# A change to a kernel

A Trainium2 kernel in raw Bass. Each change is traced through the code before it is run; then its result is given, and at the end why.

## The inputs

From the reference program:

~~~python
D_MODEL = 2048
BATCH = 1
SEQ = 256
DEPTH = 2
SB_HEADS = 8
SB_HEAD_DIM = 128
SB_WIDTH = SB_HEADS * SB_HEAD_DIM
QUERY_BLOCK = 128
SSM_WIDTH = D_MODEL // 4
SSM_GROUP = 16
SSM_GROUPS = SSM_WIDTH // SSM_GROUP
SSM_STATE = 64
SCAN_CHUNK = 128
DT_MIN = 1e-3
DT_MAX = 1e-1
MEM_TOKENS = 256
MEM_HEADS = 4
MEM_HEAD_DIM = 128
MEM_WIDTH = MEM_HEADS * MEM_HEAD_DIM
N_BRANCHES = 3
IN_WIDTH = 3 * SB_WIDTH + SSM_WIDTH + MEM_WIDTH + N_BRANCHES * D_MODEL
D_FF = ((8 * D_MODEL + 3 * 256 - 1) // (3 * 256)) * 256
DN_ALPHA = (2 * DEPTH) ** 0.25
DN_BETA = (8 * DEPTH) ** -0.25
LN_EPS = 1e-5
kernel_name = "hybrid_sb_s5_mem_deepnorm"
~~~

The reference program's inputs, by name, type and shape:

~~~text
x: float32 [1, 256, 2048]
mem: float32 [1, 256, 2048]
w_in: float32 [2, 2048, 10240]
b_in: float32 [2, 10240]
sb_w_out: float32 [2, 1024, 2048]
ssm_lambda_re: float32 [2, 32, 64]
ssm_lambda_im: float32 [2, 32, 64]
ssm_log_dt: float32 [2, 32]
ssm_b_re: float32 [2, 32, 64, 16]
ssm_b_im: float32 [2, 32, 64, 16]
ssm_c_re: float32 [2, 32, 16, 64]
ssm_c_im: float32 [2, 32, 16, 64]
ssm_d: float32 [2, 512]
ssm_w_glu: float32 [2, 512, 1024]
ssm_w_out: float32 [2, 512, 2048]
mem_w_kv: float32 [2, 2048, 1024]
mem_w_out: float32 [2, 512, 2048]
w_o: float32 [2, 2048, 2048]
ln1_g: float32 [2, 2048]
ln1_b: float32 [2, 2048]
ffn_w_gate_up: float32 [2, 2048, 11264]
ffn_w_down: float32 [2, 5632, 2048]
ln2_g: float32 [2, 2048]
ln2_b: float32 [2, 2048]
~~~

## The kernel

This version passes the check below. Parts that the changes do not touch are left out, as marked.

~~~python
from contextlib import ExitStack
import numpy as np
import concourse.bass as bass
from concourse import mybir
F32 = mybir.dt.float32
F32R = mybir.dt.float32r
BF16 = mybir.dt.bfloat16
I32 = mybir.dt.int32
ACT = mybir.ActivationFunctionType
ALU = mybir.AluOpType
AX_X = mybir.AxisListType.X
P = 128
T = 256
TT = T // P
D = 2048
KD = D // P
# ... lines 17 to 26 left out
SCALE = float(P) ** -0.5
# ... lines 28 to 33 left out
PHASES = {
# ... lines 35 to 59 left out
def filled(ph, l, i, c):
    _, slots, dmas = PHASES[ph]
# ... lines 62 to 66 left out
def reuse_distance(ph, c):
    turns, slots, _ = PHASES[ph]
# ... lines 69 to 71 left out
    before = PHASES[ORDER[ORDER.index(ph) - 1]][1]
# ... lines 73 to 87 left out
def trunk(nc, x, mem, w_in, b_in, sb_w_out, lam_re_d, lam_im_d, log_dt_d, b_re_d, b_im_d, c_re_d,
# ... lines 89 to 91 left out
    with ctx:
        def sb(name, shape, dt=F32, stack=ctx):
            return stack.enter_context(nc.sbuf_tensor(name, shape, dt))
        def sem(name):
            return ctx.enter_context(nc.semaphore(name))
# ... lines 97 to 101 left out
        xs = sb("xs", [P, KD, 2 * T], F32R)
        mT = sb("mT", [P, KD, 2 * T], F32R)
        rows = sb("rows", [P, TT, D])
# ... lines 105 to 156 left out
        mem_rows = sb("mem_rows", [P, TT, D], stack=region)
# ... lines 158 to 179 left out
        diag = sb("diag", [P, TT, P], stack=region)
        region.close()
        region = ExitStack()
        xf = sb("xf", [P, 4, T], stack=region)
# ... lines 184 to 189 left out
        ident = sb("ident", [P, P])
# ... lines 191 to 198 left out
        st = sb("st", [P, TT, 4, 6])
        mv = sb("mv", [P, TT, 2])
        rv = sb("rv", [P, 5, TT])
# ... lines 202 to 204 left out
        bank = [banks[:, b, :] for b in range(8)]
        BU, Z, S, VO, Y = (bank[2], bank[3], bank[4], bank[6]), bank[4], bank[5], bank[6], bank[7]
        U_BANK = ((6, 7, 4, 5), (4, 5, 6, 7))
        raw_full = [sem(f"raw_full{s}") for s in range(RAWS)]
        hi_ready, lo_ready, half_done = sem("hi_ready"), sem("lo_ready"), sem("half_done")
        first_out, tile_out, rows_out = sem("first_out"), sem("tile_out"), sem("rows_out")
        odd_step, dt_step, c_out = sem("odd_step"), sem("dt_step"), sem("c_out")
        ssm_T, ssm_out = sem("ssm_T"), sem("ssm_out")
        x_in, mem_in = [sem(f"x_in{q}") for q in range(4)], [sem(f"mem_in{q}") for q in range(2)]
        par_in, ssm_in = sem("par_in"), sem("ssm_in")
        masks, consts = sem("masks"), sem("consts")
        par_T, par_out = sem("par_T"), sem("par_out")
        init_T, init_hi, init_lo = sem("init_T"), sem("init_hi"), sem("init_lo")
        setup = sem("setup")
        tab_T, tab_out = sem("tab_T"), sem("tab_out")
        tab_saved = [sem(f"tab_saved{q}") for q in range(5)]
        memT_saved, memT_full = sem("memT_saved"), sem("memT_full")
        tab_b_full, tab_c_full, du_done = sem("tab_b_full"), sem("tab_c_full"), sem("du_done")
        pw_ready, pads = sem("pw_ready"), sem("pads")
        bar_first, bar_rest, blk_out = sem("bar_first"), sem("bar_rest"), sem("blk_out")
        bc_in = [sem(f"bc{l}_in") for l in range(DEPTH)]
        bu_done, bu_copied, ks_step, y_done = sem("bu_done"), sem("bu_copied"), sem("ks_step"), sem("y_done")
        gelu_step, gelu_act = sem("gelu_step"), sem("gelu_act")
        z_done, soft_act, sp_step, tri_done, w_ready = (sem("z_done"), sem("soft_act"), sem("sp_step"),
                                                        sem("tri_done"), sem("w_ready"))
        vt_done, v_copied, attn_done = sem("vt_done"), sem("v_copied"), sem("attn_done")
        s_done, sm_step, p_exp = sem("s_done"), sem("sm_step"), sem("p_exp")
        pt_done, pt_copied, o_hi, o_lo = sem("pt_done"), sem("pt_copied"), sem("o_hi"), sem("o_lo")
        glu_th, glu_m, glu_hi, glu_lo = sem("glu_th"), sem("glu_m"), sem("glu_hi"), sem("glu_lo")
# ... lines 234 to 239 stand in the diff
        ffn_th, ffn_step, ffn_hi, ffn_lo = sem("ffn_th"), sem("ffn_step"), sem("ffn_hi"), sem("ffn_lo")
        gb_in, stored = sem("gb_in"), sem("stored")
        dve_affine, diag_ready = sem("dve_affine"), sem("diag_ready")
        pe_affine, act_affine = sem("pe_affine"), sem("act_affine")
        def bias_col(l, tile):
            return par[:, l, bass.ds(tile, 1)]
        def glu_pair(t):
            return (bran[:, 2, :], part[:]) if t % 2 else (bran[:, 0, :], bran[:, 1, :])
        def norm_cols(l, which, k):
            if which == 0:
                return par[:, l, 80 + k:81 + k], par[:, l, 96 + k:97 + k]
            return par[:, 2, 32 * l + k:32 * l + k + 1], par[:, 2, 32 * l + 16 + k:32 * l + 17 + k]
        def sums_no(ph, l, i, k):
            return i * (SUMS_FF if ph == "FF" else 2) + (l * SUMS_LAYER + (SUMS_WO if ph == "FF" else 0) + k)
        def next_chunk(ph, l, i, c):
            if c + 1 < len(PHASES[ph][1]):
                return ph, l, i, c + 1
            if PHASES[ph][0] > 1:
                return ph, l, i + 1, 0
            return ORDER[ORDER.index(ph) + 1], l, 0, 0
        MAGIC = 12582912.0
        def V(k):
            return sc[:, k, :]
        def chain(eng, done, spare):
            step = [0]
            def link(ins):
                step[0] += 1
                ins.then_inc(done, 1)
                eng.wait_ge(done, step[0])
# ... lines 269 to 291 left out
        PE_PIECES = [(0, 0, 4), (0, 1, 5), (0, 2, 6), (0, 3, 7), (1, 0, 0), (1, 1, 1)]
        DVE_PIECES = [(1, 2), (1, 3)]
        def piece(t, m, c):
            return t[:, m, 512 * c:512 * c + 512]
        block = ctx.enter_context(nc.Block())
        @block.sync
        def _(sp):
            for j, d in enumerate((lam_re_d, lam_im_d)):
# ... lines 300 to 302 left out
            def load_x(q):
                sp.dma_start(rows[:, :, 512 * q:512 * q + 512],
# ... lines 305 to 319 left out
            def two_columns(a, b, k0):
                def pieces(r):
                    rr = r.rearrange("p (k n) -> p k n", n=256)
                    return [(rr[:, :, j * P:(j + 1) * P],
                             w.rearrange("(k p) n -> p k n", p=P)[:, k0:k0 + 8, col:col + P])
                            for j, (w, col) in enumerate((a, b))]
                return pieces
            def load_ssm(l):
                for j, d in enumerate((b_re_d, b_im_d)):
                    sp.dma_start(b_nat[:, j, 16 * l:16 * l + 16, :],
                                 d[l].rearrange("(j g) p c -> (g p) j c", g=2)).then_inc(bc_in[l], 16)
                for j, d in enumerate((c_re_d, c_im_d)):
                    sp.dma_start(c_nat[:, j, 4 * l:4 * l + 4, :],
                                 d[l].rearrange("(q g) c p -> (g c) q p", g=8)).then_inc(bc_in[l], 16)
            for l in range(DEPTH):
# ... lines 335 to 351 left out
                def branch_turn(ph, i, t):
# ... lines 353 to 357 left out
                    for c, (src, col) in enumerate(cols):
# ... lines 359 to 397 left out
                def load_norm(v, part):
                    sp.wait_ge(resid_done, 4 * v + 2 * part)
                    for j, gb in enumerate(((ln1_g, ln1_b), (ln2_g, ln2_b))[v % 2]):
                        sp.dma_start(gbh[:, j, :], bass.AP(tensor=gb[v // 2].tensor,
                                                           offset=gb[v // 2].offset + 1024 * part,
                                                           ap=[[0, P], [1, 1024]])).then_inc(gbh_in, 16)
                if l:
                    sp.wait_ge(glu_lo, 4 * l + 4)
                    load_norm(2 * l - 1, 0)
                for i in range(2):
                    for c in range(8):
                        if l and i == 0 and c == 6:
                            load_norm(2 * l - 1, 1)
                        if i == 1 and c == 3:
                            load_norm(2 * l, 0)
                        load("WO", l, i, c, block_rows(w_o[l], slice(2 * c, 2 * c + 2), 1024 * i))
                def ffn_loads(i, first=False):
                    for c in range(8):
                        load("FF", l, i, c, column_pair(w_gu[l], i * 512 + (D_FF * ((c // 2) % 2) + 256 * (c // 4)),
                                                        8 * (c % 2)))
                    if first:
                        load_norm(2 * l, 1)
                    for c in range(4):
                        load("FF", l, i, 8 + c, block_rows(w_down[l], bass.ds(i * 4 + 2 * (c % 2), 2),
                                                           1024 * (c // 2)))
                ffn_loads(0, True)
                with sp.Fori(1, 10) as i:
                    ffn_loads(i)
                ffn_loads(10)
            sp.wait_ge(lo_ready, 2 * CH_ALL + HALF_CREDIT)
# ... lines 428 to 439 stand in the diff
            pool.memset(ident[:], 0.0).then_inc(masks, 1)
            pool.memset(ntri[:], -1.0).then_inc(masks, 1)
            pool.memset(nones[:], -1.0).then_inc(masks, 1)
            pool.memset(nbig[:], -1e30).then_inc(masks, 1)
            pool.iota(oddi[:], pattern=[[0, 1]], base=0, channel_multiplier=1).then_inc(masks, 1)
            pool.wait_ge(masks, 5)
            pool.affine_select(out=ident[:], in_=ident[:], compare_op=ALU.not_equal, fill=1.0, base=0,
                               pattern=[[-1, P]], channel_multiplier=1).then_inc(masks, 1)
            pool.affine_select(out=ntri[:], in_=ntri[:], compare_op=ALU.is_ge, fill=0.0, base=0,
                               pattern=[[-1, P]], channel_multiplier=1).then_inc(masks, 1)
            pool.affine_select(out=nbig[:], in_=nbig[:], compare_op=ALU.is_ge, fill=0.0, base=0,
                               pattern=[[-1, P]], channel_multiplier=1).then_inc(masks, 1)
            link, ts, tt, stt, exp, count = chain(pool, setup, 0)
            pool.wait_ge(ssm_in, 48)
            link(pool.tensor_copy(ssm_nat[0:GROUPS, 2, :].rearrange("p (g s) -> p g s", g=2),
                                  dt_nat[0:GROUPS, :].rearrange("p (g s) -> p g s", s=1)
                                  .broadcast_to([GROUPS, 2, STATE])))
            link(pool.memset(b_blk[:].rearrange("p a q c -> p (a q c)"), 0.0))
            pool.wait_ge(dt_step, ANGLE_STEPS)
            tt(V(9), V(5), V(5), ALU.mult)
            ts(V(10), V(9), -1.9515295891e-4, 8.3321608736e-3, ALU.mult, ALU.add)
            tt(V(10), V(10), V(9), ALU.mult)
            stt(V(10), V(10), -1.6666654611e-1, V(9), ALU.add, ALU.mult)
            stt(V(10), V(10), 1.0, V(5), ALU.add, ALU.mult)
            ts(V(11), V(9), 2.443315711809948e-5, -1.388731625493765e-3, ALU.mult, ALU.add)
            tt(V(11), V(11), V(9), ALU.mult)
            stt(V(11), V(11), 4.166664568298827e-2, V(9), ALU.add, ALU.mult)
            stt(V(11), V(11), -0.5, V(9), ALU.add, ALU.mult)
            ts(V(11), V(11), 1.0, None, ALU.add)
# ... lines 469 to 519 left out
            for dst, (src, f) in enumerate(((0, f_re), (1, f_im), (1, f_re), (0, f_im))):
# ... lines 521 to 544 left out
        def _(act):
# ... lines 546 to 566 left out
            def first_half(ph, l, i, k, src, ready, bias=None, scale=1.0):
# ... lines 568 to 570 left out
                if bias is None:
                    ins = act.activation(tmp[:, k % 2, :], src[:, 0:T], ACT.Copy, scale=scale)
                else:
                    ins = act.activation(tmp[:, k % 2, :], src[:, 0:T], ACT.Identity, bias=bias, scale=scale)
# ... lines 575 to 578 left out
            act.activation(ident_r[:], ident[:], ACT.Copy).then_inc(consts, 1)
            act.activation(ident_b[:], ident[:], ACT.Copy).then_inc(consts, 1)
# ... lines 581 to 599 left out
            for k in range(2 * KD):
                dst = xs if k < KD else mT
# ... lines 602 to 611 left out
            def c_blocks(q0, q1):
# ... lines 613 to 616 left out
                for r in range(2):
                    for g2 in range(2):
                        which = 2 * r + (1 - g2)
                        act.activation(c_blk[:, r, q0:q1, 64 * g2:64 * g2 + 64], c_nat[:, r, q0:q1], ACT.Identity,
                                       bias=0.0, scale=odd[:, which:which + 1]).then_inc(c_out, 1)
            def b_blocks(j0, j1):
                act.wait_ge(setup, 2)
                if j0 == 0:
                    act.wait_ge(bar_first, 6)
                else:
                    act.wait_ge(bar_rest, 6)
                for r in range(2):
                    for g2 in range(2):
                        v = b_blk[64 * g2:64 * g2 + 64, r].rearrange("p q (j c) -> p (q j) c", c=32)
                        act.activation(v[:, j0:j1, GC * g2:GC * g2 + GC], b_bar[64 * g2:64 * g2 + 64, 2 * r, j0:j1],
                                       ACT.Copy).then_inc(blk_out, 1)
            c_blocks(0, 1)
            act.wait_ge(init_lo, 2 * KD)
            act.dma_start(memT_save, mT[:].rearrange("p k t -> p (k t)").bitcast(F32)).then_inc(memT_saved, 16)
            def load_tables(n, a, full):
                act.dma_start(tab[:, 2 * a:2 * a + 2].rearrange("p a c -> p (a c)"),
                              tab_save.rearrange("q p c -> p q c")[:, bass.ds(n, 1), 2 * a * P:(2 * a + 2) * P]
                              ).then_inc(full, 16)
            def norm(l, which):
                v = 2 * l + which
                ph, i, c = ("U", 0, 0) if which else ("FF", 0, 0)
                def centre(q):
                    y = rows[:, 1, CENTRES[q]:CENTRES[q + 1]]
                    if q == 0:
                        act.wait_ge(ln_step, LN_STEPS * (v + 1))
                    act.activation(y, y, ACT.Identity, bias=rv[:, 4, 1:2], scale=rv[:, 1, 1:2]).then_inc(norm_act, 1)
                def affine(k):
                    g, b = norm_cols(l, which, k)
                    act.wait_ge(ln_T, 16 * v + k + 1)
                    if k >= 4:
# ... lines 652 to 657 stand in the diff
                    else:
                        act.wait_ge(aff_dve, 8 * v + k // 2 + 1)
                    act.activation(xs[:, k, 0:T], xf[:, k % 4, :], ACT.Copy).then_inc(xs_hi, 1)
                split_next(ph, l + which, i, c)
                if which:
                    for h in range(2):
                        hi_half("U", l + 1, 0, 2, h)
# ... lines 665 to 671 stand in the diff
                        hi_part(k)
                    hi_part(k + 1)
                    if k in (2, 4):
                        centre(2 + k // 2)
                    if k in (10, 14) and not which:
                        hi_half("FF", l, 0, 2, (k - 10) // 4)
                    if which:
                        for j in NORM_SPLITS.get(k, ()):
                            if j < 8:
                                hi_half("U", l + 1, 0, j // 2, j % 2)
                            else:
                                branch_half(l + 1, j % 2)
            for l in range(DEPTH):
                for k, col in enumerate((None, None, bias_col(l, 24), bias_col(l, 28))):
                    first_half("U", l, 0, k, bank[U_BANK[l][k]], done("U", l, 0, 1 if l and k < 2 else 3), col)
                    if l == 0 and k == 1:
                        b_blocks(0, 4)
                def table(q):
                    act.wait_ge(tab_T, q + 1)
                    if q == 0:
                        act.activation(tab[:].rearrange("p a c -> p (a c)"), bank[2][:, :], ACT.Copy).then_inc(tab_out, 1)
                        return
                    s = (q - 1) % 5
                    if q > 5:
                        act.wait_ge(tab_saved[s], 16)
                    act.activation(stage[:, s, :], bank[2 + q % 2][:, :], ACT.Copy).then_inc(tab_out, 1)
                    act.wait_ge(tab_out, q + 1)
                    act.dma_start(tab_save[q], stage[:, s, :]).then_inc(tab_saved[s], 16)
                def branch_turn(ph, i, turn, first=False):
                    n = turn + 4 * l
# ... lines 702 to 704 left out
                    def tile(c, bias_tile=None, scale=1.0, bias=None):
                        if bias is None and bias_tile is not None:
                            bias = bias_col(l, bias_tile)
                        first_half(ph, l, i, c, bank[c % 2], done(ph, l, i, c), bias, scale)
# ... lines 709 to 714 left out
                    def softplus(e):
# ... lines 716 to 719 left out
                        act.activation(soft[:], soft[:], ACT.Exp, scale=-1.0).then_inc(soft_act, 1)
                        act.wait_ge(soft_act, n * 6 + (3 * e + 2))
                        act.activation(soft[:], soft[:], ACT.Ln, bias=1.0).then_inc(soft_act, 1)
# ... lines 723 to 744 left out
                    tile(0, scale=SCALE, bias=qb_s[:, l, bass.ds(turn * 2, 1)])
# ... lines 746 to 749 left out
                    act.activation(gel_y[:], u_f[:], ACT.Identity, bias=0.0, scale=bias_col(l, turn + 112)
# ... lines 751 to 754 left out
                    for t in range(TT):
                        act.wait_ge(sm_step, n * 5 + 7)
                        act.wait_ge(pt_done, n + 1)
                        act.activation(prob[:, t, :], S[:, t * T:(t + 1) * T], ACT.Exp, bias=sm[:, 2 + t:3 + t],
                                       scale=SCALE, accum_out=sm[:, 4 + t:5 + t]).then_inc(p_exp, 1)
# ... lines 760 to 764 left out
                    for t in range(TT):
                        act.activation(prob[:, t, :], prob[:, t, :], ACT.Copy, scale=sm[:, 6 + t:7 + t]
# ... lines 767 to 782 left out
                    tile(3, scale=SCALE, bias=qb_s[:, l, bass.ds(turn * 2 + 1, 1)])
# ... lines 784 to 826 left out
                    act.activation(gel_t[:], gel_t[:], ACT.Tanh, scale=0.7978845608028654).then_inc(gelu_act, 1)
                    act.wait_ge(gelu_step, n * 5 + 9)
                    act.activation(gT[:, bass.ds(turn, 1), 0:T], gel_t[:], ACT.Copy, scale=0.5).then_inc(gelu_act, 1)
# ... lines 830 to 836 left out
                def gate_tanh(b, ph, i, k):
                    act.wait_ge(tile_out, tile_no(ph, l, i, k) + (1 + TILE_CREDIT))
                    act.activation(gate[:, b, :], gate[:, b, :], ACT.Tanh, scale=0.5).then_inc(gate_th, 1)
# ... lines 840 to 845 left out
                def glu_tanh(t):
                    gated = glu_pair(t)[1]
                    act.wait_ge(tile_out, tile_no("GLU", l, 0, 2 * t + 4) + 1 + TILE_CREDIT)
                    act.activation(gated, gated, ACT.Tanh, scale=0.5).then_inc(glu_th, 1)
                def glu_high(t):
                    act.wait_ge(glu_m, 4 * l + t + 1)
                    act.activation(ssmT[:, t, 0:T], glu_pair(t)[0], ACT.Copy, scale=0.5).then_inc(glu_hi, 1)
# ... lines 853 to 866 left out
                for k in range(3):
                    first_half("GLU", l, 0, 11 + k, bank[1 + k], done("GLU", l, 0, 5, 0 if k == 0 else 1), scale=0.5)
                with act.Fori(0, 15) as i:
                    for b, c, k in GATES:
# ... lines 871 to 873 left out
                        if b == 0:
                            split_next("G", l, i, 1)
                            for k in range(3):
                                first_half("G", l, i, 1 + k, bank[1 + k], done("G", l, i, 1, 0 if k == 0 else 1),
                                           scale=0.5)
# ... lines 879 to 886 left out
                def ffn_turn(i, first, last):
                    n = i + 11 * l
                    for c in range(12):
                        if last and c == 11:
                            if not last_l:
                                for h in range(2):
                                    hi_half("U", l + 1, 0, 0, h)
                        elif c in (2, 4, 6, 8):
                            hi_half("FF", l, i, c + 1, 1)
                        elif not (first and c < 2):
                            split_next("FF", l, i, c)
                        if c < 8 and c % 2:
                            q, a = c // 2, c // 4
                            hi_half("FF", l, i, c + 2, 0)
                            act.wait_ge(half_done, done("FF", l, i, c))
                            act.wait_ge(tile_out, tile_no("FF", l, i, q) + 1)
                            act.activation(pt[:, q % 2], banks[:, PAIR_BANK[q]:PAIR_BANK[q] + 2, 0:T], ACT.Copy
                                           ).then_inc(first_out, 1)
                            if q % 2 == 0:
                                act.wait_ge(tile_out, tile_no("FF", l, i, q) + (1 + TILE_CREDIT))
                                act.activation(th[:], gg[:], ACT.Tanh, scale=0.5).then_inc(ffn_th, 1)
                            else:
                                act.wait_ge(ffn_step, n * 4 + (2 * a + 2 + 2))
                                act.activation(hT[:, 2 * a:2 * a + 2, 0:T], hh[:], ACT.Copy).then_inc(ffn_hi, 1)
                ffn_turn(0, True, False)
                with act.Fori(1, 10) as i:
                    ffn_turn(i, False, False)
                ffn_turn(10, False, True)
                if not last_l:
                    norm(l, 1)
            act.wait_ge(ln_step, LN_STEPS * 2 * DEPTH - 1)
            for m in range(TT):
                act.activation(diag[:, m, :], ident[:], ACT.Copy, scale=rv[:, 1, m:m + 1]).then_inc(diag_ready, 1)
# ... lines 920 to 925 stand in the diff
            dve.sem_inc(lo_ready, HALF_CREDIT)
            dve.sem_inc(tile_out, TILE_CREDIT)
            for s, v in ((y_done, 4), (bu_copied, 2), (ks_step, 1), (gelu_step, 5), (sp_step, 2), (tri_done, 1),
                         (attn_done, 3), (w_ready, 1), (v_copied, 1), (vt_done, 3), (z_done, 1), (s_done, 1),
                         (pt_copied, 1), (sm_step, 5), (pt_done, 1), (o_lo, 1), (merge_step, 5), (merge_lo, 1),
                         (ffn_step, 2), (ffn_lo, 1)):
                dve.sem_inc(s, v)
            dve.wait_ge(masks, 8)
            dve.tensor_scalar(oddi[:], oddi[:], 4, 1, ALU.logical_shift_right, ALU.bitwise_and).then_inc(odd_step, 1)
            dve.wait_ge(odd_step, 1)
            dve.tensor_copy(odd[:, 0:1], oddi[:]).then_inc(odd_step, 1)
            dve.wait_ge(odd_step, 2)
            dve.tensor_scalar(odd[:, 1:2], odd[:, 0:1], -1.0, 1.0, ALU.mult, ALU.add).then_inc(odd_step, 1)
            dve.wait_ge(odd_step, 3)
            dve.tensor_scalar(odd[:, 2:4], odd[:, 0:2], -1.0, None, ALU.mult).then_inc(odd_step, 1)
            def lo_half(slot, s, h, gh):
                dve.wait_ge(hi_ready, gh + 1)
                dve.tensor_tensor(lo[:, s, :], raw[:, slot, h * HALF:(h + 1) * HALF], hi[:, s, :].bitcast(F32),
                                  ALU.subtract).then_inc(lo_ready, 1)
            def split_next(ph, l, i, c):
                nxt = next_chunk(ph, l, i, c)
                slot = PHASES[nxt[0]][1][nxt[3]]
                for h in range(2):
                    lo_half(slot, hl_slot(ph, c + 1, h), h, chunk_no(ph, l, i, c) * 2 + (2 + h))
            def take(ph, l, i, k, src, dst, scale=1.0):
                t = tile_no(ph, l, i, k)
                dve.wait_ge(first_out, t + 1)
                dve.scalar_tensor_tensor(out=dst, in0=src[:, T:2 * T], scalar=scale, in1=tmp[:, k % 2, :],
                                         op0=ALU.mult, op1=ALU.add).then_inc(tile_out, 1)
            link, ts, tt, stt, exp, count = chain(dve, dt_step, 1)
# ... lines 956 to 982 left out
            for k in range(2 * KD):
                dst = xs if k < KD else mT
# ... lines 985 to 1003 left out
            def norm(l, which):
                v = 2 * l + which
# ... lines 1006 to 1011 left out
                if which and l < DEPTH - 1:
                    weight_half(l + 1, 2)
                dve.wait_ge(stats_done, 8 * v + 8)
                for m in range(TT):
# ... lines 1016 to 1027 left out
                lnk(dve.scalar_tensor_tensor(out=r, in0=t, scalar=5.0, in1=r, op0=ALU.add, op1=ALU.mult))
                if v == 2 * DEPTH - 1:
                    def scaled(m, c):
                        y = piece(rows, m, c)
                        dve.scalar_tensor_tensor(out=y, in0=y, scalar=mv[:, m, 0:1], in1=piece(raw, 0, c),
                                                 op0=ALU.subtract, op1=ALU.mult).then_inc(dve_affine, 1)
                    dve.wait_ge(gb_in, 32)
                    for j, (m, c, _) in enumerate(PE_PIECES):
                        scaled(m, c)
                    for j, (m, c) in enumerate(DVE_PIECES):
                        scaled(m, c)
                        dve.wait_ge(dve_affine, len(PE_PIECES) + 2 * j + 1)
                        y = piece(rows, m, c)
                        dve.scalar_tensor_tensor(out=y, in0=y, scalar=rv[:, 1, m:m + 1], in1=piece(raw, 1, c),
                                                 op0=ALU.mult, op1=ALU.add).then_inc(dve_affine, 1)
                    return
                lnk(dve.scalar_tensor_tensor(out=rv[:, 4, :], in0=mv[:, :, 0], scalar=-1.0, in1=r, op0=ALU.mult,
                                             op1=ALU.mult))
                assert k[0] == LN_STEPS
                ph, i, c = ("U", 0, 0) if which else ("FF", 0, 0)
                nxt = next_chunk(ph, l + which, i, c)
                def centre(q):
                    y = rows[:, 0, CENTRES[q]:CENTRES[q + 1]]
                    dve.tensor_scalar(y, y, mv[:, 0, 0:1], rv[:, 1, 0:1], ALU.subtract, ALU.mult).then_inc(norm_done, 1)
                def affine(k):
                    g, b = norm_cols(l, which, k)
                    dve.wait_ge(ln_T, 16 * v + k + 1)
                    if k >= 4:
                        dve.wait_ge(xs_lo, 16 * v + k - 3)
                    dve.tensor_scalar(xf[:, k % 4, :], bank[k % 4][:, 0:T], g, b, ALU.mult, ALU.add
                                      ).then_inc(aff_dve, 1)
                def lo_part(k):
                    dve.wait_ge(xs_hi, 16 * v + k + 1)
                    dve.tensor_tensor(xs[:, k, T:2 * T], xf[:, k % 4, :], xs[:, k, 0:T].bitcast(F32), ALU.subtract
                                      ).then_inc(xs_lo, 1)
                def split(h):
                    if h == 0:
                        dve.wait_ge(lo_ready, chunk_no(ph, l + which, i, c) * 2 + (2 + HALF_CREDIT))
                    lo_half(PHASES[nxt[0]][1][nxt[3]], hl_slot(ph, c + 1, h), h,
                            chunk_no(ph, l + which, i, c) * 2 + (2 + h))
                if which:
                    weight_half(l + 1, 3)
                def second_pair(h):
                    lo_half(PHASES["FF"][1][2], hl_slot("FF", 2, h), h, chunk_no("FF", l, 0, 2) * 2 + h)
                centre(0)
                centre(1)
                affine(0)
                if which:
                    weight_half(l + 1, 4)
                centre(2)
                for k in range(2, KD, 2):
                    affine(k)
                    lo_part(k - 2)
                    lo_part(k - 1)
                    if k < 6:
                        centre(2 + k // 2)
                    if k == 4 and not which:
                        split(0)
                    if k == 8 and not which:
                        split(1)
                    if k == 12 and not which:
                        second_pair(0)
                    if which and k % 4 == 0:
                        weight_half(l + 1, 4 + k // 4)
                    if which and k == 14:
# ... lines 1093 to 1095 left out
                if which:
# ... lines 1097 to 1099 left out
            def residual(v, q):
                y = rows[:, :, 512 * q:512 * q + 512]
# ... lines 1102 to 1104 left out
                dve.scalar_tensor_tensor(out=y, in0=y, scalar=ALPHA,
                                         in1=gbh[:, 0:1, c:c + 512].broadcast_to([P, TT, 512]), op0=ALU.mult,
                                         op1=ALU.mult).then_inc(resid_step, 1)
                dve.wait_ge(resid_step, 4 * v + q + 1)
                dve.scalar_tensor_tensor(out=y, in0=gbh[:, 1:2, c:c + 512].broadcast_to([P, TT, 512]), scalar=ALPHA,
                                         in1=y, op0=ALU.mult, op1=ALU.add).then_inc(resid_done, 1)
            def add_rows(m, n, src, ready, stats=(), scale=1.0):
                y = rows[:, m, n:n + 512 * src.shape[1]]
                y2 = y.rearrange("p (a c) -> p a c", c=512)
                dve.wait_ge(*ready)
                if scale == 1.0:
                    dve.tensor_tensor(y2, y2, src, ALU.add).then_inc(rows_out, 1)
                else:
                    dve.scalar_tensor_tensor(out=y2, in0=y2, scalar=scale, in1=src, op0=ALU.mult, op1=ALU.add
# ... lines 1119 to 1121 left out
            def row_stats(m, n, count, before):
                dve.wait_ge(rows_out, before + 1)
                for j in range(count):
                    dve.bn_stats(st[:, m, n // 512 + j, :], rows[:, m, n + 512 * j:n + 512 * j + 512]
                                 ).then_inc(stats_done, 1)
            def last_sums(ph, l, i, c, base, scale=1.0):
                for m in range(TT):
                    for j in range(2):
# ... lines 1130 to 1132 left out
                        add_rows(m, 1024 + 512 * j, banks[:, base + k:base + k + 1, :], ready,
                                 (sums_no(ph, l, i if ph == "FF" else 0, 2 + k),), scale)
            for l in range(DEPTH):
# ... lines 1136 to 1140 left out
                for k, dst in enumerate((vm_f, km_f, u_f, qm_f)):
# ... lines 1142 to 1144 left out
                def branch_turn(ph, i, turn, first=False):
# ... lines 1146 to 1149 left out
                    def tile(c, dst, scale=1.0):
                        take(ph, l, i, c, bank[c % 2], dst[:], scale)
                    def scan_states(pair, first, last_):
                        def steps(e):
# ... lines 1154 to 1156 left out
                            def sums(which, back):
                                return blocks[:, e, which, :, 32 - back:32 + T // 4 - back]
# ... lines 1159 to 1190 left out
                    def out_lo(k, src, dst, hi_part):
                        dve.wait_ge(o_hi, n * 3 + (k + 1))
                        dve.tensor_tensor(dst, src[:, T:2 * T], hi_part.bitcast(F32), ALU.subtract).then_inc(o_lo, 1)
# ... lines 1194 to 1353 left out
                for i in range(2):
# ... lines 1355 to 1361 left out
                    if i == 0:
                        for m in range(TT):
# ... lines 1364 to 1370 left out
                def ffn_turn(i, first, last):
# ... lines 1372 to 1374 left out
                    for c in range(12):
# ... lines 1376 to 1383 left out
                        if last and c == 9:
                            row = [(m, 0, banks[:, 4 + 2 * m:6 + 2 * m, :],
                                    (half_done, chunk_no("FF", l, i, 9) * 2 + (2 + HALF_CREDIT))) for m in range(TT)]
# ... lines 1387 to 1390 left out
                            for m in range(TT):
# ... lines 1392 to 1414 left out
                        elif c in (9, 11):
# ... lines 1416 to 1420 left out
                            elif not last:
                                for m in range(TT):
# ... lines 1423 to 1431 left out
        def _(pe):
# ... lines 1433 to 1462 left out
            def block_half(ph, l, i, c, h, src, k, base, first, last):
                s = hl_slot(ph, c, h)
                pe.wait_ge(lo_ready, chunk_no(ph, l, i, c) * 2 + (h + 1 + HALF_CREDIT))
                for m in range(TT):
# ... lines 1467 to 1469 left out
            def block_tail(ph, l, i, c, src, k, base, first):
                pe.wait_ge(lo_ready, chunk_no(ph, l, i, c) * 2 + (2 + HALF_CREDIT))
                for m in range(TT):
# ... lines 1473 to 1485 left out
            for a in range(3):
                ins = pe.transpose(bank[7][:, 32 * a:32 * a + 32], ssm_nat[0:GROUPS, a, :], ident[0:GROUPS, 0:GROUPS])
            ins.then_inc(ssm_T, 1)
            def early_turn(k):
                src = rows if k < KD else mem_rows
# ... lines 1491 to 1496 left out
                for m in range(TT):
                    ins = pe.transpose(bank[k % 4][:, m * P:(m + 1) * P],
                                       src[:, m, (k % KD) * P:(k % KD + 1) * P], ident[:])
                ins.then_inc(init_T, 1)
            for k in range(4):
                early_turn(k)
            for k in range(2 * KD):
                if k + 4 < 2 * KD:
                    early_turn(k + 4)
                pe.wait_ge(init_lo, k + 1)
                if k == KD:
                    pe.wait_ge(par_out, 2)
                kk = k % KD
                pair_k("U", 0, 0, k // 8, kk, 4 if k < KD else 6, kk == KD - 1, xs if k < KD else mT)
                if k == 11:
                    pe.wait_ge(par_in, 16 * 12)
                    pe.wait_ge(ssm_out, 1)
                    for a, n in ((0, 116), (1, 116), (2, 64)):
                        ins = pe.transpose(bank[7][:, a * P:a * P + n], par_nat[0:n, a, :], ident[0:n, 0:n])
                    ins.then_inc(par_T, 1)
            pe.wait_ge(consts, 2)
            def norm(l, which, step):
                v = 2 * l + which
                def turn(k):
                    ready = 1 if k == 0 else 2 + k // 4
                    pe.wait_ge(norm_done, 5 * v + ready)
                    pe.wait_ge(norm_act, 5 * v + ready)
                    if k >= 4:
                        if k % 2:
                            pe.wait_ge(aff_act, 8 * v + (k - 4) // 2 + 1)
                        else:
                            pe.wait_ge(aff_dve, 8 * v + (k - 4) // 2 + 1)
                    for m in range(TT):
# ... lines 1530 to 1535 stand in the diff
                            for k2 in range(4):
                                turn(k2)
                        pair_k("U", l + 1, 0, k // 8, k, 4, k == KD - 1, mT)
                else:
                    for k in range(4):
                        turn(k)
                for k in range(KD):
                    if k + 4 < KD and (k or which):
                        turn(k + 4)
                    pe.wait_ge(xs_lo, 16 * v + k + 1)
                    step(k)
                    if k == 0 and not which:
                        turn(4)
            for l in range(DEPTH):
                if l:
                    def first_state(k):
                        pair_k("U", l, 0, 2 + k // 8, k, 6, k == KD - 1, xs)
                    pe.wait_ge(memT_full, 16 * l)
                    norm(l - 1, 1, first_state)
                def table(q):
                    if q == 0:
                        pe.wait_ge(blk_out, 4)
                        pe.wait_ge(c_out, 4)
                    else:
                        pe.wait_ge(tab_out, q - 1)
                        pe.wait_ge(blk_out, 8)
                        pe.wait_ge(c_out, 8)
                    for r in range(4):
                        src = (b_blk, c_blk)[r // 2][:, r % 2, q, :]
                        ins = pe.transpose(bank[2 + q % 2][:, r * P:(r + 1) * P], src, ident[:])
                    ins.then_inc(tab_T, 1)
                def branch_turn(ph, i, turn, first=False):
# ... lines 1568 to 1615 left out
                    def v_turn(k, src, o):
                        pe.wait_ge(v_copied, n * 3 + (k + 1))
                        for t in range(2):
                            ins = pe.transpose(o[:, t * P:(t + 1) * P], src[:, t * P:(t + 1) * P], ident[:])
# ... lines 1620 to 1632 left out
                    half(0, xs, 0)
                    first_table(0)
                    if first:
                        half(0, xs, 1)
# ... lines 1637 to 1641 left out
                    if not first:
                        half(0, xs, 1)
                    got(-1)
                    for t in range(TT):
# ... lines 1646 to 1648 left out
                    gemm(1, xs)
                    gemm(2, xs)
# ... lines 1651 to 1656 left out
                    for mt in range(2):
                        for t in range(TT):
                            ins = pe.transpose(S[:, mt * T + t * P:mt * T + (t + 1) * P],
                                               prob[:, t, mt * P:(mt + 1) * P], ident[:])
                    ins.then_inc(pt_done, 1)
                    half(3, xs, 0)
                    first_table(3)
                    first_table(4)
                    half(3, xs, 1)
# ... lines 1666 to 1670 left out
                    half(4, xs, 0)
                    first_table(7)
                    half(4, xs, 1)
# ... lines 1674 to 1676 left out
                    gemm(5, xs)
# ... lines 1678 to 1683 left out
                    if last:
                        pe.wait_ge(tile_out, tile_no("GLU", l, 0, 0) + 1)
                        for h in range(2):
                            product("GLU", l, 0, 0, h, bank[0], xs, 8 * h, h == 0, h == 1)
# ... lines 1688 to 1693 left out
                    if last:
                        pe.wait_ge(tile_out, tile_no("GLU", l, 0, 1) + 1)
                        for h in range(2):
                            product("GLU", l, 0, 1, h, bank[1], xs, 8 * h, h == 0, h == 1)
# ... lines 1698 to 1700 left out
                    if last:
                        pe.wait_ge(tile_out, tile_no("GLU", l, 0, 0) + 1 + TILE_CREDIT)
                        product("GLU", l, 0, 2, 0, bank[0], xs, 0, True, False)
                    else:
                        gemm(8, xs)
                        half(9, xs, 0)
                    if last:
                        product("GLU", l, 0, 2, 1, bank[0], xs, 8, False, True)
# ... lines 1709 to 1711 left out
                    if not last:
                        half(9, xs, 1)
# ... lines 1714 to 1765 left out
                with pe.Fori(0, 15) as i:
                    def gate_product(c, k):
                        pe.wait_ge(tile_out, tile_no("G", l, i, k) - 1)
                        for h in range(2):
                            product("G", l, i, c, h, bank[k], xs, 8 * h, h == 0, h == 1)
                    gate_product(0, 0)
                    branch_products("G", i, 1, 1)
                    gate_product(2, 4)
                    gate_product(3, 5)
                for i in range(2):
                    pe.wait_ge(tile_out, tile_no("G", l, 14, (3, 5)[i]) + 1 + TILE_CREDIT)
                    for c in range(8):
                        if i and c == 7:
                            block_tail("WO", l, i, c, mT, 2 * c, 4, False)
                        else:
                            for h in range(2):
                                k = 2 * c + h
                                if i == 0:
                                    pe.wait_ge(merge_lo, 16 * l + k + 2)
                                block_half("WO", l, i, c, h, mT, k, 4 * i, k == 0, k == KD - 1)
                def ffn_pair(i, q):
                    for k in range(KD):
                        pair_k("FF", l, i, 2 * q + k // 8, k, PAIR_BANK[q], k == KD - 1, xs)
                def ffn_down(i, last):
                    n = i + 11 * l
                    for nn in range(2):
                        for k in range(4):
                            if nn == 0:
                                pe.wait_ge(ffn_lo, n * 2 + (k // 2 + 2))
                            if last and nn and k == 2:
                                block_tail("FF", l, i, 11, hT, 2, 0, False)
                            elif not (last and nn and k == 3):
                                block_half("FF", l, i, 8 + 2 * nn + k // 2, k % 2, hT, k, (4, 0)[nn], k == 0, k == 3)
                def freed(i, q):
                    pe.wait_ge(rows_out, sums_no("FF", l, i, 0) - (4 - (0, 1, 2, 3)[q] - 1))
                def first_pair(k):
                    if k == 0:
# ... lines 1803 to 1809 stand in the diff
                    ffn_pair(0, q)
                ffn_down(0, False)
                def ffn_turn(i, last):
                    for q in range(4):
                        freed(i, q)
                        ffn_pair(i, q)
                    ffn_down(i, last)
                with pe.Fori(1, 10) as i:
                    ffn_turn(i, False)
                ffn_turn(10, True)
            pe.wait_ge(gb_in, 32)
            at = sums_no("FF", DEPTH - 1, 10, 0)
            for j, (m, c, b) in enumerate(PE_PIECES):
                pe.wait_ge(rows_out, at + (2 if b >= 4 else 3 + b))
                pe.matmul(bank[b], ident[:], piece(raw, 1, c), start=True, stop=False)
            for j, (m, c, b) in enumerate(PE_PIECES):
                pe.wait_ge(diag_ready, m + 1)
                pe.wait_ge(dve_affine, j + 1)
                pe.matmul(bank[b], diag[:, m, :], piece(rows, m, c), start=False, stop=True).then_inc(pe_affine, 1)
def hl_slot(ph, c, h):
    return (2 * c + h) % HLS
ANGLE_STEPS = 25
DT_STEPS = 39
F_STEPS = 52
SETUP_STEPS = 97
_INS = ["x", "mem", "w_in", "b_in", "sb_w_out", "ssm_lambda_re", "ssm_lambda_im", "ssm_log_dt", "ssm_b_re",
        "ssm_b_im", "ssm_c_re", "ssm_c_im", "ssm_d", "ssm_w_glu", "ssm_w_out", "mem_w_kv", "mem_w_out", "w_o",
        "ln1_g", "ln1_b", "ffn_w_gate_up", "ffn_w_down", "ln2_g", "ln2_b"]
def kernel(**inputs):
    import concourse.bacc as bacc
# ... lines 1840 to 1850 left out
~~~

## The check

Each version is built for the chip and then run in the instruction-level simulator with its race detector on. The run must end, and the outputs must be finite and agree with the reference within bounds. A version can fail by a data race, a semaphore race, a deadlock, NaN or inf, wrong values, a read of memory that it has not written, or a refusal by the build. The simulator fills memory that was never written with NaN and refuses most reads of bytes that still belong to an earlier tile. The race detector takes semaphore waits and drains, with what follows from them, as order. Queue order serves between TensorE's matmuls and transposes, except in the row-tile case below; on another engine it does not order a compute instruction's write after an earlier compute instruction's read, whatever the distance. It also counts as data races, when nothing orders them, two engines on one PSUM bank and 32-partition quadrant, reads included; two matmuls from different row tiles of one tiling mode into one bank and quadrant; and two Pool instructions in which different Q7 cores both read or both write the same 16 partitions, the cores being counted from each operand's start partition. A wait on an engine's compute instruction covers its earlier compute instructions. Most reads of SBUF or PSUM bytes last written under another tensor's name are refused, padding included.

## Change 1, to the kernel above

~~~diff
--- before.py
+++ after.py
@@ -234,6 +234,7 @@
         gate_th, merge_step, merge_hi, merge_lo = (sem("gate_th"), sem("merge_step"), sem("merge_hi"),
                                                    sem("merge_lo"))
         stats_done, ln_step, norm_done, ln_T = sem("stats_done"), sem("ln_step"), sem("norm_done"), sem("ln_T")
+        ln_T_first = sem("ln_T_first")
         aff_dve, aff_act, xs_hi, xs_lo = sem("aff_dve"), sem("aff_act"), sem("xs_hi"), sem("xs_lo")
         norm_act, sum_tail = sem("norm_act"), sem("sum_tail")
         gbh_in, resid_step, resid_done = sem("gbh_in"), sem("resid_step"), sem("resid_done")
@@ -428,12 +429,19 @@
             for j, v in enumerate((ln2_g[DEPTH - 1], ln2_b[DEPTH - 1])):
                 sp.dma_start(raw[:, j, :], bass.AP(tensor=v.tensor, offset=v.offset, ap=[[0, P], [1, D]])
                              ).then_inc(gb_in, 16)
-            for j, (m, c, _) in enumerate(PE_PIECES):
+            def store_copied(j):
+                m, c, _ = PE_PIECES[j]
                 sp.wait_ge(act_affine, j + 1)
                 sp.dma_start(out[0, m * P:(m + 1) * P, 512 * c:512 * c + 512], piece(rows, m, c)).then_inc(stored, 16)
-            for j, (m, c) in enumerate(DVE_PIECES):
+            def store_formed(j):
+                m, c = DVE_PIECES[j]
                 sp.wait_ge(dve_affine, len(PE_PIECES) + 2 * j + 2)
                 sp.dma_start(out[0, m * P:(m + 1) * P, 512 * c:512 * c + 512], piece(rows, m, c)).then_inc(stored, 16)
+            for j in range(len(PE_PIECES) - 2):
+                store_copied(j)
+            store_formed(0)
+            store_copied(len(PE_PIECES) - 2)
+            store_formed(1)
             sp.wait_ge(stored, 16 * TT * 4)
         @block.gpsimd
         def _(pool):
@@ -652,6 +660,10 @@
                         act.wait_ge(xs_lo, 16 * v + k - 3)
                     act.activation(xf[:, k % 4, :], bank[k % 4][:, 0:T], ACT.Identity, bias=b, scale=g
                                    ).then_inc(aff_act, 1)
+                def hi_first():
+                    g, b = norm_cols(l, which, 0)
+                    act.wait_ge(ln_T_first, l + 1)
+                    act.activation(xs[:, 0, 0:T], bank[6][:, 0:T], ACT.Identity, bias=b, scale=g).then_inc(xs_hi, 1)
                 def hi_part(k):
                     if k % 2:
                         act.wait_ge(aff_act, 8 * v + k // 2 + 1)
@@ -665,7 +677,10 @@
                 centre(0)
                 centre(1)
                 centre(2)
-                hi_part(0)
+                if which:
+                    hi_part(0)
+                else:
+                    hi_first()
                 for k in range(0, KD, 2):
                     affine(k + 1)
                     if k:
@@ -920,6 +935,9 @@
             for j, (m, c, b) in enumerate(PE_PIECES):
                 act.wait_ge(pe_affine, j + 1)
                 act.activation(piece(rows, m, c), bank[b], ACT.Copy).then_inc(act_affine, 1)
+            m, c, _ = PE_PIECES[-1]
+            act.wait_ge(act_affine, len(PE_PIECES))
+            act.dma_start(out[0, m * P:(m + 1) * P, 512 * c:512 * c + 512], piece(rows, m, c)).then_inc(stored, 16)
         @block.vector
         def _(dve):
             dve.sem_inc(half_done, HALF_CREDIT)
@@ -1530,6 +1548,10 @@
                         ins = pe.transpose(bank[k % 4][:, m * P:(m + 1) * P],
                                            rows[:, m, k * P:(k + 1) * P], ident[:])
                     ins.then_inc(ln_T, 1)
+                    if k == 0 and not which:
+                        for m in range(TT):
+                            ins = pe.transpose(bank[6][:, m * P:(m + 1) * P], rows[:, m, 0:P], ident[:])
+                        ins.then_inc(ln_T_first, 1)
                 if which:
                     for k in range(KD):
                         if k == 14:
@@ -1803,7 +1825,7 @@
                         pe.wait_ge(rows_out, sums_no("FF", l, 0, 0))
                     pair_k("FF", l, 0, k // 8, k, PAIR_BANK[0], k == KD - 1, xs)
                 pe.wait_ge(rows_out, sums_no("WO", l, 1, 0))
-                for k in range(24):
+                for k in range(20):
                     pe.matmul(bank[0], ident_r[:], xs[:, k % KD, :], start=True, stop=True)
                 norm(l, 0, first_pair)
                 for q in range(1, 4):
~~~

### Trace

1. The hunks, in order.
- New semaphore `ln_T_first`.
- Sync: the final stores become `store_copied(0..3)`, `store_formed(0)`, `store_copied(4)`, `store_formed(1)`. Piece 5 leaves this queue. Touches `act_affine`, `dve_affine`, `stored`, `rows`, `out`.
- ScalarE: new `hi_first`, reads `bank[6][:, 0:T]`, writes `xs[:, 0, 0:T]`, increments `xs_hi`.
- ScalarE: `hi_first()` replaces `hi_part(0)` when `which` is 0.
- ScalarE: a DMA of `piece(rows, 1, 1)` to `out`, after `act_affine >= 6`.
- TensorE: two extra transposes of `rows[:, m, 0:P]` into `bank[6]` in `turn(0)` of the first norm, incrementing `ln_T_first`.
- TensorE: filler matmuls into `bank[0]` go from 24 to 20.

2. Do the final stores still add up? Sync issues 4 + 1 + 1 + 1 = 7 DMAs and ScalarE one. That is 8 × 16 = 128, equal to `16 * TT * 4`. The pieces are (0,0) to (0,3), (1,2), (1,0), (1,3) and (1,1), so each block of `out` is written once. Sync waits on `act_affine` 1 to 4, `dve_affine` 8, `act_affine` 5, `dve_affine` 10. No producer waits on `stored`, so the new order closes no cycle. The only wait is for the full 128, which needs every increment from both queues. The ScalarE DMA follows `act.wait_ge(act_affine, len(PE_PIECES))`, which covers its own sixth copy.

3. Counts of `ln_T_first` and `xs_hi`. `norm(l, 0, first_pair)` runs once per layer outside any `Fori`, and `turn(0)` is called once, from `for k in range(4)`. The semaphore reaches 1 at l = 0 and 2 at l = 1, matching `l + 1`. `hi_first` adds one to `xs_hi` as `hi_part(0)` did, so `lo_part(0)` still waits for 1 at v = 0 and 33 at v = 2. The extra transposes follow the `norm_done` and `norm_act` waits of `turn(0)`, and ScalarE runs `centre(0)` before `hi_first`. No deadlock arises here.

4. Is `bank[6]` free when the transposes write it? At i = 1 the WO products use `4 * i` = 4 as base, so banks 4 to 7, and VectorE reads them in `add_rows`. The transposes come after `pe.wait_ge(norm_done, 5 * v + 1)`. VectorE's `centre(0)` is issued after `dve.wait_ge(stats_done, 8 * v + 8)` and after those sums, and a wait on an engine's compute instruction covers its earlier compute instructions. The reads of bank 6 are therefore complete before the write.

5. Who writes `bank[6]` next, and is `hi_first`'s read finished by then? Every `step(k)` follows `pe.wait_ge(xs_lo, 16 * v + k + 1)`. At k = 0, `xs_lo` comes from `lo_part(0)`, which waits for `xs_hi >= 16v + 1`, the increment of `hi_first`. Whatever `PAIR_BANK` holds, every `pair_k` and `ffn_down` write follows that. Turns 1 to 3 write banks 1 to 3 only. VectorE's `affine(0)` reads bank 0 while ScalarE reads bank 6, so no bank is shared.

6. Do the extra transposes race with writes to `rows`? They read columns 0 to 127, the same bytes `turn(0)` reads, but they complete after the `ln_T` increment for k = 0. The later writer is `residual(v, 0)` on columns 0 to 511, which span turns 0 to 3. An order after `ln_T >= 16v + 4`, or through `affine(2)` and later, covers the extra pair, since the Trainium skill, "TensorE: Matmul & The Clock Gate", states that matmuls start and end in program order. The waits at the head of `residual` are left out.

7. What waits go away with `hi_part(0)`? It carried `act.wait_ge(aff_dve, 8 * v + 1)`.
- The read of `xf[:, 0, :]` goes away with it. VectorE's `lo_part(0)` reads that slot after its own `affine(0)` write. Before the change the order ran `affine(0)` → `aff_dve` → `hi_part(0)` → `xs_hi` → `lo_part(0)`.
- After the change, `lo_part(0)` waits on `xs_hi >= 16v + 1`, and `hi_first` waits only on `ln_T_first`. Neither depends on `aff_dve`.

8. Does any other wait order VectorE's write of `xf[:, 0, :]` before its read? The VectorE sequence for `which` = 0, v = 0:
- `centre(0)`, `centre(1)`;
- `affine(0)`: waits `ln_T >= 1`, writes `xf[:, 0, :]`, increments `aff_dve` to 1;
- `centre(2)`: no wait;
- `affine(2)`: waits `ln_T >= 3`, writes `xf[:, 2, :]`;
- `lo_part(0)`: waits `xs_hi >= 1`, reads `xf[:, 0, :]`.

`ln_T >= 3` comes from `turn(2)`, with `ready = 2 + 2 // 4` = 2. That means `norm_done >= 2`, the increment of `centre(1)`, which stands before `affine(0)`. The `aff_dve` wait in `turn` applies only for `k >= 4`. `norm_act >= 2` comes from ScalarE's `centre(1)`, which stands behind the `ln_step` wait of `centre(0)`.

`xs_hi >= 1` follows from `ln_T_first`, from `norm_done >= 1`, and from ScalarE's three `centre` calls. None of these follows `affine(0)`. No wait or drain links the write to the read. At v = 2 the numbers shift to `ln_T >= 35`, `norm_done >= 12` and `xs_hi >= 33`, and the gap is the same.

9. Does queue order on VectorE close it? The Trainium skill, "VectorE: DVE Perf Modes", warns that the per-op drain does not make a same-engine read-after-write safe, and that the vendor's compiler asks for a semaphore there. It also reports that one intervening op removed the stale read in the measured cases, and two ops stand between here. The numbers on the chip would then likely be right. The check, however, takes semaphore waits and drains as order, and grants queue order to TensorE. The kernel's `chain` helper and the `dve.wait_ge(resid_step, ...)` line place a wait on such pairs. The pair `affine(0)` write and `lo_part(0)` read of `xf[:, 0, :]` has no such edge, on any schedule.

10. The write of `xs[:, 0, 0:T]` against earlier readers. TensorE's gate products and the filler matmuls read `xs`. They precede the extra transposes in TensorE's queue, so `ln_T_first` covers them. VectorE's earlier reads of `xs` precede `centre(0)`, which `norm_done` covers.

11. Legality and values. An `ACT.Identity` with pointer `bias` and `scale` from PSUM matches `affine`, and a ScalarE write into the F32R `xs` matches `hi_part`; both operand kinds are allowed for ScalarE. The low part is `xf` minus the stored high part, so the sum equals `xf` even if the ScalarE rounding differs. The fp32 transposes fill 256 columns of one bank. The filler matmuls use `start=True, stop=True`, carry no increment, and `turn(0)` overwrites their result. Twenty in place of 24 changes only timing.

12. Weighing. The stores, the semaphore counts and `bank[6]` each close on a quoted wait. One edge is lost: `hi_part(0)` was the only link from VectorE's `affine(0)` to `lo_part(0)`. It is missing on every schedule and is first met in the first norm of layer 0. The remaining doubt is whether the detector accepts a same-engine read three instructions after the write. The forecast is a data race on `xf[:, 0, :]`.

Verdict before the run: it fails with a data race (chance of passing: 30 in 100).

### Result

The version failed with a data race.

~~~text
RaceCondition: Single-core race (core 0)
READ(xf) without proper synchronization with prior op WRITE(xf) which is DVE instruction #1125, but this READ is only synchronized with DVE instructions through #1124.
Prior Instruction I-5925 : DVE TensorScalarPtr wait:S[ln_T]>=1 out=[dt.float32@xf_set:[[1024, 128], [1, 256]]] in=[dt.float32@banks_set:[[4096, 128], [1, 256]], dt.float32@par_set+80:[[384, 128], [1, 1]], dt.float32@par_set+96:[[384, 128], [1, 1]]] op0=AluOpType.mult reverse0=False op1=AluOpType.add reverse1=False apply_transpose=False is_tensor_scalar_addr=False is_scalar_tensor_tensor=False is_tensor_tensor_scan=False negate_second_output=False  update:S[aff_dve]++1
Current Instruction I-5930 : DVE TensorTensor wait:S[xs_hi]>=1 out=[dt.float32r@xs_set+256:[[8192, 128], [1, 256]]] in=[dt.float32@xf_set:[[1024, 128], [1, 256]], dt.float32@xs_set:[[8192, 128], [1, 256]]] op=AluOpType.subtract  update:S[xs_lo]++1
~~~

## Trying a fix

Steps 7 and 8 found this fault. The write is `affine(0)` into `xf[:, 0, :]`, DVE #1125, updating `aff_dve`; the read is `lo_part(0)`, whose `S[xs_hi]>=1` comes from `hi_first`, and the read is synchronized with DVE only through #1124. A repair needs a wait on `aff_dve` before that read.

~~~diff
--- before.py
+++ after.py
@@ -1076,4 +1076,6 @@
                                       ).then_inc(aff_dve, 1)
                 def lo_part(k):
+                    if k == 0 and not which:
+                        dve.wait_ge(aff_dve, 8 * v + 1)
                     dve.wait_ge(xs_hi, 16 * v + k + 1)
                     dve.tensor_tensor(xs[:, k, T:2 * T], xf[:, k % 4, :], xs[:, k, 0:T].bitcast(F32), ALU.subtract
~~~

The wait for `8 * v + 1` counts exactly the increment of `affine(0)`, so its write to `xf` is ordered before the read. That instruction stands earlier in the same queue, so no deadlock follows. The uncounted increment of `affine(2)` comes after the counted one. Even parts from 2 on still get the edge through `hi_part`. What remains is a fault in `bank[6]`, `xs` or the split final stores that this race hid. Chance of passing: 87 in 100.

The patched version passed the check.

The run confirms the missing edge, and the added wait cures the fault for the check (the patched version was not run on a chip). It adds one wait to each first norm: the subtraction of `lo_part(0)` can no longer overlap a still unfinished `affine(0)`. All of the change stays. With `which` set, `hi_part(0)` remains, so no second place needs mending. The filler count of 20 and the split stores passed only together with the rest.

## Why change 1 failed

The rule that decides comes from the check: a VectorE read of VectorE's own write needs a semaphore wait or a drain. Before the change, `hi_part(0)` passed its `aff_dve` wait on through `xs_hi`.

The Trainium skill, "VectorE: DVE Perf Modes", measured that one intervening VectorE op removes the stale read. `centre(2)` and `affine(2)` stand between, so likely only the checker objects (not run on a chip).

The trace in hindsight. The forecast was right. Step 7 found the lost `aff_dve` wait, and step 8 decided the case by showing that the remaining chains stop at `centre(1)`; both hold. One side remark in step 11 is wrong without touching the verdict: the filler matmuls write all 512 columns of `bank[0]`, and `turn(0)` overwrites only the first 256, the columns that `affine(0)` reads.

The message settles the doubt of step 12: the detector refuses the read three instructions after the write. The patched version adds only the one wait, so the check accepts the stores, `bank[6]` and the `rows` reads.

Step 6 left `residual`'s waits open. Steps 4 and 10 rested on left-out lines for where the WO sums and earlier `xs` reads stand, and step 8 on ScalarE's unprinted `split_next`.

To carry over. When an instruction that increments a semaphore is replaced by one with different waits, list every order that the old waits passed on to that semaphore's waiters. Include a waiter's read of its own engine's earlier write, which may have been ordered only through the other engine.
